# A change to a kernel

A Trainium2 kernel in Tile for eight cores. Each change is traced through the code before it is run; then its result is given, and at the end why.

## The inputs

From the reference program:

~~~python
D_MODEL = 2048
BATCH = 1
SEQ = 256
DEPTH = 1
N_META = 16
HEAD_DIM = 64
RWKV_HEADS = 16
RWKV_WIDTH = RWKV_HEADS * HEAD_DIM
FOX_HEADS = 16
FOX_WIDTH = FOX_HEADS * HEAD_DIM
DECAY_LORA = 96
AAA_LORA = 96
GATE_LORA = 256
D_FF = -(-8 * D_MODEL // (3 * 256)) * 256
Q_BLOCK = 128
RMS_EPS = 1e-6
GN_EPS = 64e-5
ATTN_SCALE = HEAD_DIM ** -0.5
RWKV_SPLITS = (RWKV_WIDTH, 2 * RWKV_WIDTH, 3 * RWKV_WIDTH,
               3 * RWKV_WIDTH + DECAY_LORA, 3 * RWKV_WIDTH + DECAY_LORA + AAA_LORA)
RWKV_COLS = 3 * RWKV_WIDTH + DECAY_LORA + AAA_LORA + GATE_LORA
FOX_SPLITS = (FOX_WIDTH, 2 * FOX_WIDTH, 3 * FOX_WIDTH)
FOX_COLS = 3 * FOX_WIDTH + FOX_HEADS
N_IN = RWKV_COLS + FOX_COLS + 2 * D_MODEL
kernel_name = 'hybrid_rwkv7_fox_meta_gated_block'
F32 = jnp.float32
_drawn_inputs = setup_float32
def setup_float32(seed: int = 0) -> dict:
    key = jax.random.key(0)
    ks = jax.random.split(key, 24)
    nrm = lambda k, shape, scale: jax.random.normal(k, shape, F32) * scale
    Dp = DEPTH
    return {
        'x': nrm(ks[0], (BATCH, SEQ, D_MODEL), 1.0),
        'meta_tokens': nrm(ks[1], (N_META, D_MODEL), 1.0),
        'norm1_g': 1.0 + nrm(ks[2], (Dp, D_MODEL), 0.05),
        'w_in': nrm(ks[3], (Dp, D_MODEL, N_IN), D_MODEL ** -0.5),
        'rwkv_mu': jax.random.uniform(ks[4], (Dp, RWKV_COLS), F32, 0.0, 1.0),
        'rwkv_w0': jax.random.uniform(ks[5], (Dp, RWKV_WIDTH), F32, -5.0, -1.0),
        'rwkv_w2': nrm(ks[6], (Dp, DECAY_LORA, RWKV_WIDTH), 0.5 * DECAY_LORA ** -0.5),
        'rwkv_a0': nrm(ks[7], (Dp, RWKV_WIDTH), 0.1),
        'rwkv_a2': nrm(ks[8], (Dp, AAA_LORA, RWKV_WIDTH), 0.5 * AAA_LORA ** -0.5),
        'rwkv_g2': nrm(ks[9], (Dp, GATE_LORA, RWKV_WIDTH), GATE_LORA ** -0.5),
        'rwkv_k_k': 0.85 + nrm(ks[10], (Dp, RWKV_WIDTH), 0.05),
        'rwkv_k_a': 1.0 + nrm(ks[11], (Dp, RWKV_WIDTH), 0.05),
        'rwkv_r_k': nrm(ks[12], (Dp, RWKV_HEADS, HEAD_DIM), 0.1),
        'rwkv_gn_w': 1.0 + nrm(ks[13], (Dp, RWKV_WIDTH), 0.05),
        'rwkv_gn_b': nrm(ks[14], (Dp, RWKV_WIDTH), 0.01),
        'fox_q_norm_g': 1.0 + nrm(ks[15], (Dp, HEAD_DIM), 0.05),
        'fox_k_norm_g': 1.0 + nrm(ks[16], (Dp, HEAD_DIM), 0.05),
        'fox_f_bias': jax.random.uniform(ks[17], (Dp, FOX_HEADS), F32, 1.0, 4.0),
        'w_branch_a': nrm(ks[18], (Dp, RWKV_WIDTH, D_MODEL), RWKV_WIDTH ** -0.5),
        'w_branch_b': nrm(ks[19], (Dp, FOX_WIDTH, D_MODEL), FOX_WIDTH ** -0.5),
        'w_o': nrm(ks[20], (Dp, D_MODEL, D_MODEL), D_MODEL ** -0.5),
        'norm2_g': 1.0 + nrm(ks[21], (Dp, D_MODEL), 0.05),
        'w_gate_up': nrm(ks[22], (Dp, D_MODEL, 2 * D_FF), D_MODEL ** -0.5),
        'w_down': nrm(ks[23], (Dp, D_FF, D_MODEL), D_FF ** -0.5),
    }
def setup_float32(seed=0):
    import zlib
    import numpy as np
    out = dict(_drawn_inputs(seed))
    spreads = {}
    factors = {'rwkv_w2': 6.449,
     'rwkv_a0': 4.238,
     'rwkv_k_k': 21.54,
     'rwkv_k_a': 3.464,
     'rwkv_gn_w': 3.502,
     'rwkv_gn_b': 28.693,
     'fox_q_norm_g': 7.979,
     'fox_k_norm_g': 5.95}
    for name, (base, spread) in spreads.items():
        noise = np.random.default_rng([zlib.crc32(name.encode()), seed]).standard_normal(out[name].shape)
        drawn = base * np.exp(spread * noise) if base else spread * noise
        out[name] = __import__('jax').numpy.asarray(drawn.astype(out[name].dtype))
    for name, factor in factors.items():
        out[name] = (out[name] * factor).astype(out[name].dtype)
    return out
def setup_inputs():
    return {k: jnp.asarray(v).astype(jnp.bfloat16) for k, v in setup_float32(0).items()}
~~~

## The kernel

This version passes the check below. Parts that the changes do not touch are left out, as marked.

~~~python
import ml_dtypes
import numpy as np
import concourse.bass as bass
from concourse import mybir
BF = mybir.dt.bfloat16
HF = mybir.dt.float16
F32 = mybir.dt.float32
ACT = mybir.ActivationFunctionType
ALU = mybir.AluOpType
AX = mybir.AxisListType
GROUPS = [list(range(8))]
ALL = ("core_a", "core_b", "hbm")
D = 2048
L = 272
KD = 16
DFF = 5632
FH = 704
C_R, C_K, C_V, C_LORA = 0, 1024, 2048, 3072
C_FQ, C_FK, C_FV, C_F, C_G = 3520, 4544, 5568, 6592, 6608
EXPC = float(np.exp(-0.5)) * 0.5
SEG = [(0, 16, 0), (16, 128, 17), (144, 128, 146)]
def input_shard_spec():
    return {
        "rwkv_w0": (None, ALL), "rwkv_w2": (None, None, ALL), "rwkv_a0": (None, ALL),
        "rwkv_a2": (None, None, ALL), "rwkv_g2": (None, None, ALL), "rwkv_k_k": (None, ALL),
        "rwkv_k_a": (None, ALL), "rwkv_r_k": (None, ALL, None), "rwkv_gn_w": (None, ALL),
        "rwkv_gn_b": (None, ALL), "w_branch_a": (None, None, ALL), "w_branch_b": (None, None, ALL),
        "w_o": (None, None, ALL), "norm2_g": (None, ALL), "w_down": (None, None, ALL),
        "x": (None, ALL, None),
    }
# ... lines 31 to 45 left out
def kernel(tc, ins, outs):
    nc = tc.nc
    pid = nc.partition_id()
    win = ins["w_in"]
    ctab = nc.inline_tensor(_consts().astype(ml_dtypes.bfloat16), name="ctab")
    sel = np.zeros((8, 128, 2, 128), np.float32)
    for c in range(8):
# ... lines 53 to 57 left out
    with ExitStack() as es:
# ... lines 59 to 64 left out
        def T(name, shape, dt=BF):
            return sb.tile(shape, dt, name=name)
        TP = T
        def PZ(shape=(128, 272), dt=F32):
            return psz.tile(list(shape), dt, name="z")
        def PW(shape=(128, 512), dt=F32):
            return psw.tile(list(shape), dt, name="w")
        def PM(shape=(128, 512), dt=F32):
            return psm.tile(list(shape), dt, name="m")
        def PT(shape=(128, 512), dt=F32):
            return pst.tile(list(shape), dt, name="t")
        mm = nc.tensor.matmul
        V, A, G = nc.vector, nc.scalar, nc.gpsimd
        LNEXP, TANH = "natural_log_exp_and_others", "exp_and_others"
# ... lines 79 to 81 left out
        def nosync(i, before):
            tc.add_manual_dep(i.ins, before.ins.name, mybir.DependencyInfo(
                mybir.DependencyClass.NoSync, mybir.DependencyReason.DATA), reason="table order")
        def rsqrt(out, in_, scale=1.0, eps=None, behind=None):
            n = in_.shape[0]
            if eps is None:
                ln = A.activation(out, in_, ACT.Ln, scale=scale)
            else:
                ln = A.activation(out, in_, ACT.Ln, scale=scale, bias=epst[0:n, eps:eps + 1])
            if behind is not None:
                nosync(ln, behind)
            return A.activation(out, out, ACT.Exp, scale=-0.5)
        e2 = tc.sbuf_pool(name="e2", bufs=1)
        e2_ = e2.__enter__()
        def T2(name, shape, dt=BF):
            return e2_.tile(shape, dt, name=name)
        wt = {n: T2(n, [128, KD, c]) for n, c in [("w_lora", 80), ("w_k", 128), ("w_r", 128), ("w_v", 128), ("w_fq", 128),
                                                  ("w_fk", 128), ("w_fv", 128), ("w_ga", 256), ("w_gb", 256)]}
        xT = T2("xT", [128, KD, L])
        wp = tc.sbuf_pool(name="wkv", bufs=1, reuse_waits="tile")
        wp_ = wp.__enter__()
        def T(name, shape, dt=BF):
            return wp_.tile(shape, dt, name=name)
        def after(dma, trig):
            tc.add_manual_dep(dma.ins, trig.ins.name, mybir.DependencyInfo(
                mybir.DependencyClass.Sync, mybir.DependencyReason.SCHED_ONLY), reason="send first")
        es.enter_context(tc.manual_schedule(engines={mybir.EngineType.SP, mybir.EngineType.PE}))
        front = tc.manual_schedule(engines={mybir.EngineType.Activation, mybir.EngineType.DVE})
        front.__enter__()
        def warm(n):
            p = PM((128, 256))
            for i in range(n):
                mm(p[:], ident, cb[:, 0:256], start=True, stop=True)
        xs, xm = T("xs", [128, 512]), T("xm", [128, 256])
        vecg = T("vecg", [16, 128])
        cb = TP("cb", [128, 13 * 128])
        nc.sync.dma_start(out=xs[:], in_=ins["x"][0, :, :].rearrange("t (q f) -> (t q) f", q=4))
        nc.scalar.dma_start(out=cb[:, 0:4 * 128], in_=ctab[:, 0:4 * 128])
        nc.scalar.dma_start(out=vecg[:], in_=ins["norm1_g"][0, :].rearrange("(k p) -> k p", p=128))
        nc.scalar.dma_start(out=xm[:], in_=ins["meta_tokens"].rearrange("t (q f) -> (t q) f", q=8))
        A.preload_act_table_set(LNEXP)
        (ident, bd4, bd8, bd1, bdm, cen, neg, up_s, up_i, lo_d, up_d, lo_n,
         ones) = [cb[:, 128 * j:128 * (j + 1)] for j in range(13)]
        def wload(name, c0, n, k0=0, k1=KD):
            t = wt[name]
            d = nc.sync.dma_start(out=t[:, k0:k1, :], in_=win[0, :, bass.ds(c0, n)].rearrange("(k p) m -> p k m", p=128)[:, k0:k1, :])
            return t, d
        vecA, vecB, vec = T("vecA", [4, 128]), T("vecB", [5, 128]), T("vec", [7, 128])
        V.memset(vecA[:], 0.0)
        V.memset(vecB[:], 0.0)
        V.memset(vec[:], 0.0)
        mu = ins["rwkv_mu"]
        lp7 = pid % 7
        w_lora = wt["w_lora"]
        nc.sync.dma_start(out=w_lora[:, :, 0:64], in_=win[0, :, bass.ds(lp7 * 64 + C_LORA, 64)].rearrange("(k p) m -> p k m", p=128))
        nc.sync.dma_start(out=w_lora[:, :, 64:80], in_=win[0, :, C_F:C_F + 16].rearrange("(k p) m -> p k m", p=128))
        nc.sync.dma_start(out=cb[:, 4 * 128:], in_=ctab[:, 4 * 128:])
        nc.sync.dma_start(out=vecA[0:3, :], in_=mu[0, 0:3072].rearrange("(j c) -> j c", j=3)[:, bass.ds(pid * 128, 128)])
        nc.sync.dma_start(out=vecA[3:4, 0:64], in_=mu[0:1, bass.ds(lp7 * 64 + 3072, 64)])
        def vload(j, n):
            t, r = (vecB, j - 3) if j < 7 else (vec, j - 7)
            nc.sync.dma_start(out=t[r:r + 1, :], in_=ins[n][0:1, :])
        vload(3, "rwkv_w0")
        vload(4, "rwkv_a0")
        vload(5, "rwkv_k_k")
        vload(6, "rwkv_k_a")
        nc.sync.dma_start(out=vecB[4:5, 64:80], in_=ins["fox_f_bias"][0:1, :])
        w2, a2, g2 = T("w2", [64, 2, 128]), T("a2", [64, 2, 128]), T("g2", [128, 2, 128])
        for t in (w2, a2):
# ... lines 151 to 157 left out
        V.memset(kpd[:], 0.0)
        dd = T("dd", [128, 275], F32)
        G.memset(dd[:], 0.0)
        chl = TP("chl", [128, L])
        G.memset(chl[:], 0.0)
        xA = TP("xA", [128, 8, 512])
        loA = TP("loA", [64, 8, L])
        yaA, ybA = TP("yaA", [128, 8, 256]), TP("ybA", [128, 8, 256])
        h2A = TP("h2A", [128, 2, 8, 256])
        xoc = TP("xoc", [32, 8, 256])
        ssA = TP("ssA", [8, 256], F32)
        mgA = [xA[:].rearrange("p r f -> p (r f)")[:, 2048 * b:2048 * b + 2048].rearrange("p (r f) -> p r f", r=8) for b in range(2)]
        col = tc.collective(replica_groups=GROUPS, shared_outs=[t[:] for t in [xA, loA, xoc, yaA, ybA, h2A, ssA]], sems=10)
        cc = col.__enter__()
        sems = iter(cc.sems)
        def gather(out, in_, pattern="R p f -> S p R f"):
            s = next(sems)
            inc = cc.remote_dma_broadcast_einops(out, in_, remote_sem=s, repeat=pattern)
            t = cc.last_trigger
            cc.wait_inc(s, inc, acquire=[out])
            return t
        bdf = T("bdf", [128, 2, 128], F32)
        V.tensor_copy(bdf[:].rearrange("p a b -> p (a b)"), cb[:, 128:384])
        ss = T("ss", [128, 2], F32)
        junk = T("junk", [128, 512])
        junk2 = T("junk2", [128, 256])
        rs = T("rs", [128, 2], F32)
        mine = T("mine", [128, KD, 32])
        g1x = T("g1x", [128, KD, 32], F32)
        rsb = T("rsb", [128, 32], F32)
        pxt = PW((128, 4, 32, 4), BF)
        for j in range(4):
            nc.tensor.transpose(pxt[:, j, :, :].rearrange("p t q -> p (t q)"), xs[:, 128 * j:128 * j + 128], ident)
        V.scalar_tensor_tensor(junk[:], xs[:], 1.0, xs[:], ALU.mult, ALU.mult, accum_out=ss[:, 0:1])
        g1 = T("g1", [128, 16], F32)
        pg1 = PT((128, 16), BF)
        nc.tensor.transpose(pg1[:], vecg[:], ident[0:16, 0:16])
        V.tensor_copy(g1[:], pg1[:])
        gq = g1x[:].rearrange("p (q j) t -> p j t q", q=4)
        gq4 = g1[:].rearrange("p (q j o) -> p j o q", j=4, o=1)
        for j in (0, 2):
            V.tensor_tensor(gq[:, j:j + 2], pxt[:, j:j + 2], gq4[:, j:j + 2].to_broadcast([128, 2, 32, 4]), ALU.mult)
        A.activation(junk2[:], xm[:], ACT.Square, accum_out=ss[:, 1:2])
        pss_ = PW((128, 32))
        mm(pss_[:], ss[:, 0:1].to_broadcast([128, 128]), bdf[:, 0, 0:128:4], start=True, stop=True)
        rsqrt(rsb[:], pss_[:], 1.0, 0)
        mine_i = V.tensor_tensor(mine[:], g1x[:], rsb[:].rearrange("p (o t) -> p o t", o=1).to_broadcast([128, KD, 32]), ALU.mult)
        pss_ = PW((128, 1))
        mm(pss_[:], bdf[:, 1, :], ss[:, 1:2], start=True, stop=True)
        rsqrt(rs[:, 1:2], pss_[:], 1.0, 0)
        warm(6)
        xmn = T("xmn", [128, 256])
        A.preload_act_table_set(TANH)
        V.tensor_scalar(xmn[:], xm[:], rs[:, 1:2], None, ALU.mult)
        gather(xA[:], mine[:].rearrange("p k t -> p (k t)"))
        pxm = PW((128, 2, 16, 8), BF)
        for j in range(2):
            lt = nc.tensor.transpose(pxm[:, j, :, :].rearrange("p t q -> p (t q)"), xmn[:, 128 * j:128 * j + 128], ident)
        V.tensor_copy(idh[:], ident)
        V.tensor_tensor(xT[:, :, 0:16].rearrange("p (q j) t -> p j t q", q=8), pxm[:],
                        g1[:].rearrange("p (q j o) -> p j o q", j=2, o=1).to_broadcast([128, 2, 16, 8]), ALU.mult)
        warm(18)
        for i in range(8):
            o_ = xT[:, 2 * i:2 * i + 2, 16:272].rearrange("p k (r t) -> p k r t", r=8)
            i_ = xA[:].rearrange("p r (k t) -> p k r t", t=32)[:, 2 * i:2 * i + 2, :, :]
            if i in (2, 5):
                A.activation(o_, i_, ACT.Copy)
            else:
                V.tensor_copy(o_, i_)
        w_k, d = wload("w_k", pid * 128 + C_K, 128)
        after(d, mine_i)
        nc.sync.dma_start(out=w2[:, 0, :], in_=ins["rwkv_w2"][0, 0:64, :])
        nc.sync.dma_start(out=w2[0:32, 1, :], in_=ins["rwkv_w2"][0, 64:96, :])
        nc.sync.dma_start(out=a2[32:64, 0, :], in_=ins["rwkv_a2"][0, 0:32, :])
        nc.sync.dma_start(out=a2[:, 1, :], in_=ins["rwkv_a2"][0, 32:96, :])
        w_r, _ = wload("w_r", pid * 128 + C_R, 128, 0, 8)
        def proj(w, c0, m, t0=0, t1=L):
            p = PZ((m, t1 - t0))
            for k in range(KD):
                mm(p[:], w[:, k, c0:c0 + m], xT[:, k, t0:t1], start=(k == 0), stop=(k == KD - 1))
            return p
        def shifted(name, w, c0, m, j, out=None, p=None, dve=False):
            p = (proj(w, c0, m) if p is None else p)[0:m, :]
            t = T(name, [m, L], F32)
            if dve:
                V.tensor_scalar(t[:], p[:], om[0:m, j:j + 1], None, ALU.mult)
            else:
                A.activation(t[:], p[:], ACT.Copy, scale=om[0:m, j:j + 1])
            o_ = t if out is None else out
            fin_i = V.scalar_tensor_tensor(o_[:, 1:L], p[:, 0:L - 1], svA[0:m, j:j + 1], t[:, 1:L], ALU.mult, ALU.add)
            if out is not None:
                G.tensor_copy(out[:, 0:1], t[:, 0:1])
                return fin_i
            return t
        zlb = T("zlb", [64, L])
        plf = PZ((80, L))
        for k in range(KD):
            mm(plf[:], w_lora[:, k, :], xT[:, k, :], start=(k == 0), stop=(k == KD - 1))
            if k == 9:
                pvA = PT((128, 4), BF)
                nc.tensor.transpose(pvA[:], vecA[:], ident[0:4, 0:4])
                svA = T("svA", [128, 4], F32)
                V.tensor_copy(svA[:], pvA[:])
                om = T("om", [128, 4], F32)
                om_i = V.tensor_scalar(om[:], svA[:], -1.0, 1.0, ALU.mult, ALU.add)
        zl_i = shifted("zl", w_lora, 0, 64, 3, zlb, plf)
        gather(loA[:], zlb[:])
        fs = slice(64, 80)
        fraw, fa = T("fraw", [128, L], F32), T("fa", [128, L], F32)
        fmin = fraw
        V.tensor_copy(fraw[fs, :], plf[64:80, :])
        w_r, d = wload("w_r", pid * 128 + C_R, 128, 8, KD)
        after(d, zl_i)
        w_v, d = wload("w_v", pid * 128 + C_V, 128)
        nc.sync.dma_start(out=vec[5:6, 0:64], in_=ins["fox_q_norm_g"][0:1, :])
        nc.sync.dma_start(out=vec[6:7, 0:64], in_=ins["fox_k_norm_g"][0:1, :])
        nc.sync.dma_start(out=vec[2:3, :], in_=ins["rwkv_r_k"].rearrange("a h n -> a (h n)"))
        nc.sync.dma_start(out=vec[3:5, :], in_=ins["norm2_g"][0, :].rearrange("(k p) -> k p", p=128))
        vload(7, "rwkv_gn_w")
        vload(8, "rwkv_gn_b")
        w_fq, _ = wload("w_fq", pid * 128 + C_FQ, 128)
        xr = TP("xr", [32, 8, 256])
        nc.sync.dma_start(out=xr[:], in_=ins["x"][0, :, :].rearrange("t (r c) -> t r c", r=8))
        w_fk, _ = wload("w_fk", pid * 128 + C_FK, 128)
        nc.sync.dma_start(out=g2[:], in_=ins["rwkv_g2"][0].rearrange("(r p) m -> p r m", p=128))
        w_fv, _ = wload("w_fv", pid * 128 + C_FV, 128)
        selt = TP("selt", [128, 2, 128])
        nc.sync.dma_start(out=selt[:], in_=seltab[bass.ds(pid, 1), :, :].rearrange("a p (h q) -> (a p) h q", h=2))
        w_ga, _ = wload("w_ga", pid * 256 + C_G, 256)
        w_gb, _ = wload("w_gb", pid * 256 + C_G + 2048, 256)
        wb = TP("wb", [128, 8, 256])
        nc.sync.dma_start(out=wb[:], in_=ins["w_branch_b"][0].rearrange("(k p) m -> p k m", p=128))
        wa = TP("wa", [128, 8, 256])
        nc.sync.dma_start(out=wa[:], in_=ins["w_branch_a"][0].rearrange("(k p) m -> p k m", p=128))
        wo = TP("wo", [128, KD, 256])
        nc.sync.dma_start(out=wo[:], in_=ins["w_o"][0].rearrange("(k p) m -> p k m", p=128))
        pk = proj(w_k, 0, 128)
        pvB = PT((128, 5), BF)
        nc.tensor.transpose(pvB[:], vecB[:], ident[0:5, 0:5])
        sv = TP("sv", [128, 16], F32)
        V.tensor_copy(sv[:, 3:7], pvB[:, 0:4])
        V.tensor_copy(sv[:, 14:15], pvB[:, 4:5])
        hv = T("hv", [128, 16], F32)
        V.tensor_scalar(hv[:, 3:7], sv[:, 3:7], 0.5, None, ALU.mult)
        V.tensor_scalar(hv[:, 7:8], sv[:, 5:6], -1.0, None, ALU.mult)
        zk = shifted("zk", w_k, 0, 128, 1, p=pk)
        def S(j, p0=0, p1=128):
            return sv[p0:p1, j:j + 1]
        omka = T("omka", [128, 1], F32)
        V.tensor_scalar(omka[:], S(6), -0.5, 1.0, ALU.mult, ALU.add)
        tw, tg = T("tw", [64, 2, L]), g1x[:].rearrange("p (a k) t -> p a (k t)", a=2)
        A.activation(tw[:], loA[:, 0:2, :], ACT.Tanh)
        sq = T("sq", [128, L])
        A.activation(sq[:], zk[:], ACT.Square, scale=S(5))
        pr = PZ((128, L))
        rn = T("rn", [128, L], F32)
        for k in range(KD):
            mm(pr[:], w_r[:, k, :], xT[:, k, :], start=(k == 0), stop=(k == KD - 1))
            if k == 7:
                pu = PW((128, L))
                for i in range(2):
                    mm(pu[:], w2[:, i, :], tw[:, i, :], start=(i == 0), stop=(i == 1))
                pa = PW((128, L))
                for i in range(2):
                    mm(pa[:], a2[:, i, :], loA[:, 1 + i, :], start=(i == 0), stop=(i == 1))
                pn = PW((128, L))
                mm(pn[:], bd1, sq[:], start=True, stop=True)
                V.tensor_scalar(rn[:], pn[:], 1e-24, None, ALU.max)
        sd = T("sd", [128, L], F32)
        A.activation(sd[:], pu[:], ACT.Tanh, scale=0.5, bias=hv[:, 3:4])
        sa = T("sa", [128, L], F32)
        A.activation(sa[:], pa[:], ACT.Tanh, scale=0.5, bias=hv[:, 4:5])
        pre6 = A.preload_act_table_set(LNEXP)
        zr = T("zr", [128, L], F32)
        A.activation(zr[:], pr[:], ACT.Copy, scale=om[:, 0:1])
        A.activation(rn[:], rn[:], ACT.Ln)
        V.tensor_scalar(dd[:, 1:17], sd[:, 0:16], 1.0, None, ALU.add)
        V.tensor_scalar(dd[:, 17:275].rearrange("p (c t) -> p c t", c=2)[:, :, 1:129],
                        sd[:, 16:272].rearrange("p (c t) -> p c t", c=2), 1.0, None, ALU.add)
        cum = T("cum", [128, 275], F32)
        V.tensor_tensor_scan(cum[:], rstm[:], dd[:], 0.0, ALU.mult, ALU.add)
        ag = T("ag", [128, L], F32)
        V.tensor_scalar(ag[:], sa[:], 0.5, 0.5, ALU.mult, ALU.add)
        c3 = cum[:, 17:275].rearrange("p (c t) -> p c t", c=2)
        cumr = T("cumr", [128, 275], F32)
        G.tensor_copy(cumr[:, 0:17], cum[:, 0:17])
        V.tensor_tensor(cumr[:, 17:275].rearrange("p (c t) -> p c t", c=2), c3,
                        c3[:, :, 64:65].to_broadcast([128, 2, 129]), ALU.subtract)
        G.tensor_tensor(ag[:], zk[:], ag[:], ALU.mult)
        V.scalar_tensor_tensor(zr[:, 1:L], pr[:, 0:L - 1], svA[:, 0:1], zr[:, 1:L], ALU.mult, ALU.add)
        Ep, Em = T("Ep", [128, 275], F32), T("Em", [128, 275], F32)
        A.activation(Ep[:], cumr[:], ACT.Exp, scale=-EXPC)
        A.activation(rn[:], rn[:], ACT.Exp, scale=-0.5)
        em_i = A.activation(Em[:], cumr[:], ACT.Exp, scale=EXPC)
        def E3(e, off):
            return e[:, 17:275].rearrange("p (c t) -> p c t", c=2)[:, :, off:off + 128]
        def X3(x, p=slice(0, 128)):
            return x[p, 16:272].rearrange("p (c t) -> p c t", c=2)
        arc, arm = T("arc", [128, 2, 2, 128]), T("arm", [128, 16])
        bt, kt = T("bt", [128, 272]), T("kt", [128, 272])
        kf, kb, zE, zEm = T("kf", [128, L], F32), T("kb", [128, L], F32), sd[:, 0:256].rearrange("p (c t) -> p c t", c=2), T("zEm", [128, 16], F32)
        G.tensor_tensor(arc[:, :, 1, :], X3(zr), E3(Ep, 1), ALU.mult)
        V.scalar_tensor_tensor(zE, X3(zk), hv[:, 7:8], E3(Ep, 0), ALU.mult, ALU.mult)
        for c, c0 in ((0, 0), (1, 144)):
            c1 = 144 + 128 * c
            V.scalar_tensor_tensor(kb[:, c0:c1], ag[:, c0:c1], S(5), rn[:, c0:c1], ALU.mult, ALU.mult)
            V.tensor_tensor(arc[:, c, 0, :], zE[:, c, :], rn[:, c1 - 128:c1], ALU.mult)
            bt_i = V.tensor_tensor(bt[:, c1 - 128:c1], kb[:, c1 - 128:c1], E3(Em, 1)[:, c, :], ALU.mult)
        warm(3)
        zv = T("zv", [128, L], F32)
        zvb = T("zvb", [128, L])
        fac = T("fac", [128, L], F32)
        A.activation(fac[:], sa[:], ACT.Identity, scale=hv[:, 6:7], bias=omka[:])
        G.tensor_tensor(kf[:], zk[:], fac[:], ALU.mult)
        G.tensor_tensor(X3(kt), X3(kf), E3(Em, 1), ALU.mult)
        btm, ktm = T("btm", [128, 16]), T("ktm", [128, 16])
        G.tensor_tensor(btm[:], kb[:, 0:16], Em[:, 1:17], ALU.mult)
        G.tensor_tensor(ktm[:], kf[:, 0:16], Em[:, 1:17], ALU.mult)
        gq = T("gq", [128, 1], F32)
        front.__exit__(None, None, None)
        s_ = next(sems)
        inc = cc.remote_dma_broadcast_einops(xoc[:], xr[:], remote_sem=s_, rearrange="R P S F -> S P R F")
        cc.wait_inc(s_, inc, acquire=[xoc[:]])
        qT = T("qT", [128, 256])
        ybt = TP("ybt", [128, 256])
# ... lines 383 to 386 left out
        def filler():
            def piece(w, c0, t0=0, t1=L):
                p = PZ((128, t1 - t0))
                for k in range(KD):
                    mm(p[:], w[:, k, c0:c0 + 128], xT[:, k, t0:t1], start=(k == 0), stop=(k == KD - 1))
                    yield p
            def squares(p):
                n = p.shape[1]
                s = wk.tile([128, L], BF, name="fsq")
                A.activation(s[:, 0:n], p[:], ACT.Square)
                c = wk.tile([128, L], F32, name="fpc")
                V.tensor_copy(c[:, 0:n], p[:])
                return s[:, 0:n], c
            def rstd(s):
                n = s.shape[1]
                pm = PZ((128, n))
                mm(pm[:], bdm, s, start=True, stop=True)
                r = wk.tile([128, L], F32, name="frs")
                marks["ln"] = rsqrt(r[:, 0:n], pm[:], 1.0, 0, pre6)
                return r
# ... lines 407 to 422 left out
            tv = zv
            nosync(A.activation(tv[:], p[:], ACT.Copy, scale=om[:, 2:3]), em_i)
            nosync(A.activation(zvb[:, 0:1], p[:, 0:1], ACT.Copy, scale=om[:, 2:3]), em_i)
            nosync(V.scalar_tensor_tensor(zvb[:, 1:L], p[:, 0:L - 1], svA[:, 2:3], tv[:, 1:L], ALU.mult, ALU.add), marks["late"])
            yield "stop"
            for p in piece(w_fq, 0, 16):
# ... lines 429 to 442 left out
            for h in range(2):
                ph = slice(64 * h, 64 * h + 64)
                V.scalar_tensor_tensor(kpd[ph, h, :], ck[ph, :], S(13, 64 * h, 64 * h + 64), r[ph, :], ALU.mult, ALU.mult)
            yield from fv_
            fb = sv[64:80, 14:15]
            nosync(A.activation(fa[fs, :], fraw[fs, :], ACT.Abs, bias=fb), marks["late"])
            nosync(G.tensor_scalar(fmin[fs, :], fraw[fs, :], fb, 0.0, ALU.add, ALU.min), marks["late"])
            A.activation(fa[fs, :], fa[fs, :], ACT.Exp, scale=-1.0)
            A.activation(fa[fs, :], fa[fs, :], ACT.Ln, bias=1.0)
            G.tensor_tensor(fmin[fs, :], fmin[fs, :], fa[fs, :], ALU.subtract)
            cc_ = fa
            V.tensor_tensor_scan(cc_[fs, :], rstm[fs, 1:2].to_broadcast([16, L]), fmin[fs, :], 0.0, ALU.mult, ALU.add)
            G.tensor_copy(chl[fs, :], cc_[fs, :])
            G.tensor_tensor(chl[96:112, :], cc_[fs, :], chl[fs, :], ALU.subtract)
            def gate(i, b=None):
                w = (w_ga, w_gb)[i // 2]
                ts = slice(0, 256) if b is None else slice(128 * b, 128 * b + 128)
                for p in piece(w, 128 * (i % 2), 16 + ts.start, 16 + ts.stop):
                    yield
                if "tanh" in marks:
                    tc.keep_in_program_order(A.activation(th[:, i, ts], p[:], ACT.Tanh, scale=0.5))
                else:
                    (V.tensor_copy if i % 2 else A.copy)(gz[:, i, ts], p[:])
                    marks["gz"].append((i, ts))
            pe = {}
            def scores(h, b):
                nk = 144 + 128 * b
                p = (PM if b else PT)((128, L))
                mm(p[:, 0:nk], qT[:, 128 * b:128 * b + 128], kpd[:, h, 0:nk], start=True, stop=False)
                mm(p[:, 0:nk], selt[:, h, :], chl[:, 0:nk], start=False, stop=False)
                mm(p[:, nk - 128:nk], ident, neg, start=False, stop=True)
                nmx, sm = T(f"nmx{h}{b}", [128, 1], F32), T(f"sm{h}{b}", [128, 1], F32)
                V.tensor_reduce(nmx[:], p[:, 0:nk], AX.X, ALU.max, negate=True)
                pe[h, b] = T(f"pe{h}{b}", [128, L])
                A.activation(pe[h, b][:, 0:nk], p[:, 0:nk], ACT.Exp, bias=nmx[:], accum_out=sm[:])
                V.reciprocal(sm[:], sm[:])
                V.tensor_scalar(pe[h, b][:, 0:nk], pe[h, b][:, 0:nk], sm[:], None, ALU.mult)
# ... lines 480 to 497 left out
            def apply(po, h, PTc0, PTc1, PTm):
                ph = slice(64 * h, 64 * h + 64)
                mm(po[ph, :], fvt[1][:, ph], PTc0[:], start=True, stop=False)
                mm(po[ph, 128:256], fvt[2][:, ph], PTc1[:], start=False, stop=False)
                mm(po[ph, :], fvt[0][:, ph], PTm[:], start=False, stop=True)
            def some(g, n):
                for _ in range(n):
                    if next(g, 1) == 1:
                        return
                    yield
# ... lines 508 to 537 left out
        def F(n):
            for _ in range(n):
                u = next(fill_, None)
                if isinstance(u, str):
                    return u
        def late_vectors():
            pv = PT((128, 7), BF)
            nc.tensor.transpose(pv[:], vec[:], ident[0:7, 0:7])
            A.activation(sv[:, 7:14], pv[:], ACT.Copy)
            nosync(V.tensor_copy(sv[64:128, 12:14], sv[0:64, 12:14]), marks["late"])
            V.tensor_scalar(gq[:], S(12), 0.125, None, ALU.mult)
# ... lines 549 to 551 left out
        def bcm(m):
            return m.rearrange("p (a f) -> p a f", a=1).to_broadcast([128, 2, 128])
        def half(c):
            H = (0, 1)
            def HT(n, shape=(128, 2, 128), dt=HF):
                return T(f"{n}_{c}", list(shape), dt)
# ... lines 558 to 585 left out
            def km(h):
                pK = PW((128, 2, 128))
                ph = slice(64 * h, 64 * h + 64)
                mm(pK[:].rearrange("p a t -> p (a t)"), kt[ph, sl], arc[ph, c, :, :].rearrange("p a t -> p (a t)"),
                   start=True, stop=True)
                V.tensor_tensor(KMs[c][:, h, :, :], pK[:], cb[:, 7 * 128:9 * 128].rearrange("p (m t) -> p m t", m=2), ALU.mult)
# ... lines 592 to 598 left out
            A.activation(AA4[:], p[:], ACT.Copy)
            def xstep(name, lhs, rhs, dt=HF, add=True):
                px = PW((128, 2, 128))
                for h in H:
                    mm(px[:, h, :], lhs[:, h, :], rhs[:, h, :], start=True, stop=True)
                o = HT(name, dt=dt)
                if add:
                    V.tensor_tensor(o[:], px[:], rhs[:], ALU.add)
                else:
                    V.tensor_copy(o[:], px[:])
                return o
            X2T = xstep("X2T", AA2[:, 0], X1T)
            km(1)
            RHS = HT("RHS", dt=BF)
            def tok_v():
                pt = PT((128, 2, 128), BF)
                nc.tensor.transpose(pt[:, 0, :], zvb[:, sl], ident)
                nc.tensor.transpose(pt[:, 1, :], arc[:, c, 0, :], ident)
                vt[c + 1] = T(f"vt{c + 1}", [128, 128])
                A.activation(vt[c + 1][:], pt[:, 0, :], ACT.Copy)
                A.activation(RHS[:, :, 0:64], pt[:, 1, :].rearrange("p (h d) -> p h d", h=2), ACT.Copy)
            def tok_k():
                pt = PT((128, 2, 128), BF)
                nc.tensor.transpose(pt[:, 0, :], bt[:, sl], ident)
                nc.tensor.transpose(pt[:, 1, :], kt[:, sl], ident)
                bk = T(f"bk{c}", [128, 2, 128])
                A.activation(bk[:], pt[:], ACT.Copy)
                btk[c + 1], ktk[c + 1] = bk[:, 0, :], bk[:, 1, :]
# ... lines 627 to 648 left out
            MM = HT("MM", (128, 2, 2, 128))
            A.activation(MM[:], p[:], ACT.Copy)
            R = xstep("R0", X4T, RHS, BF, False)
# ... lines 652 to 660 left out
            R = xstep("R1", MM[:, 1], R, BF)
# ... lines 662 to 669 left out
            R = xstep("R2", M2[:, 1], R, BF)
# ... lines 671 to 674 left out
        def meta():
            H = (0, 1)
            yield
            A1T, A1, XT = [T("m" + n, [16, 2, 16], HF) for n in ("A1T", "A1", "X1T")]
            AKT, RHS = T("mAKT", [16, 2, 16]), T("mRHS", [16, 2, 64])
            def b16(m):
                return m[0:16, 0:16].rearrange("p (a f) -> p a f", a=1).to_broadcast([16, 2, 16])
            for h in H:
                p = (PT if h else PM)((16, 3, 16))
                ph = slice(64 * h, 64 * h + 64)
                mm(p[:, 0, :], btm[ph, :], arm[ph, :], start=True, stop=True)
                mm(p[:, 1, :], arm[ph, :], btm[ph, :], start=True, stop=True)
                mm(p[:, 2, :], ktm[ph, :], arm[ph, :], start=True, stop=True)
                V.tensor_tensor(A1T[:, h, :], p[:, 0, :], up_s[0:16, 0:16], ALU.mult)
                V.tensor_tensor(A1[:, h, :], p[:, 1, :], lo_d[0:16, 0:16], ALU.mult)
                V.tensor_tensor(AKT[:, h, :], p[:, 2, :], up_s[0:16, 0:16], ALU.mult)
            V.tensor_tensor(XT[:], A1T[:], b16(idh[:]), ALU.add)
            yield
            m3 = T("m3", [16, 3, 128])
            pt = PT((16, 3, 128), BF)
            for i, src in enumerate((zvb, btm, ktm)):
                nc.tensor.transpose(pt[:, i, :], src[:, 0:16], ident)
            A.activation(m3[:], pt[:], ACT.Copy)
            vt[0], btk[0], ktk[0] = m3[:, 0, :], m3[:, 1, :], m3[:, 2, :]
            a, aT = A1, A1T
            for lev in range(4):
                p = PM((16, 3, 2, 16))
                if lev:
                    for h in H:
                        mm(p[:, 2, h, :], a[:, h, :], XT[:, h, :], start=True, stop=True)
                if lev < 3:
                    for h in H:
                        mm(p[:, 0, h, :], aT[:, h, :], a[:, h, :], start=True, stop=True)
                        mm(p[:, 1, h, :], a[:, h, :], aT[:, h, :], start=True, stop=True)
                    n = T(f"mAA{lev}", [16, 2, 2, 16], HF)
                    V.tensor_copy(n[:], p[:, 0:2])
                    a, aT = n[:, 0], n[:, 1]
                if lev:
                    n = T(f"mX{lev}", [16, 2, 16], HF)
                    V.tensor_tensor(n[:], p[:, 2], XT[:], ALU.add)
                    XT = n
                if lev == 2:
                    pR = PW((16, 2, 64))
                    for h in H:
                        mm(pR[:, h, :], AKT[:, h, :], vt[0][:, 64 * h:64 * h + 64], start=True, stop=True)
                    A.activation(RHS[:], pR[:], ACT.Copy)
                yield
            p = PM((16, 2, 64))
            for h in H:
                mm(p[:, h, :], XT[:, h, :], RHS[:, h, :], start=True, stop=True)
            A.activation(Rm[:], p[:], ACT.Copy)
            yield
        def terms():
            rk = T("rk", [128, 256])
            G.tensor_tensor(rk[:], zr[:, 16:], kf[:, 16:], ALU.mult)
            G.tensor_scalar(rk[:], rk[:], S(9), None, ALU.mult)
            pgs = T("pgs", [128, 256], F32)
            bon = T("bon", [128, 256], F32)
            pgw = T("pgw", [128, 256], F32)
            out_terms.extend([bon, pgw])
            yield
            for i in range(2):
                tc.keep_in_program_order(A.activation(tg[64 * i:64 * i + 64, :, :], loA[:, 3 + i:7:2, 16:], ACT.Exp, scale=-1.0))
                yield
            A.activation(tg, tg, ACT.Ln, bias=1.0)
            yield
            tgb = T("tgb", [128, 2, 256])
            A.activation(tgb[:], tg, ACT.Exp, scale=-1.0)
            yield
            pg = PT((128, 256))
            for i in range(2):
                mm(pg[:], g2[:, i, :], tgb[:, i, :], start=(i == 0), stop=(i == 1))
            A.activation(pgs[:], pg[:], ACT.Copy)
            yield
            pb = PT((128, 256))
            mm(pb[:], bd1, rk[:], start=True, stop=True)
            A.activation(bon[:], pb[:], ACT.Copy)
            G.tensor_tensor(bon[:], bon[:], zvb[:, 16:], ALU.mult)
            G.tensor_scalar(bon[:], bon[:], S(8), None, ALU.add)
            G.tensor_tensor(bon[:], bon[:], pgs[:], ALU.mult)
            G.tensor_scalar(pgw[:], pgs[:], S(7), None, ALU.mult)
        out_terms = []
        F(9)
        gens = [half(0), half(1), meta(), terms()]
        next(gens[0])
        F(3)
        next(gens[1])
        F(5)
        F(4)
        next(gens[2])
        next(gens[3])
        fills = [4, 4, 0, 0]
        while gens:
            keep = []
            for g, n in zip(gens, fills):
                if next(g, 1) is None:
                    F(n)
                    keep.append((g, n))
            gens, fills = [k[0] for k in keep], [k[1] for k in keep]
        bon, pgw = out_terms
        PH = [slice(0, 64), slice(64, 128)]
        esc = T("esc", [128, 2], F32)
        nosync(V.tensor_tensor(esc[:, 0:1], Ep[:, 16:17], Em[:, 17:18], ALU.mult), marks["late"])
        nosync(V.tensor_tensor(esc[:, 1:2], Ep[:, 145:146], Em[:, 146:147], ALU.mult), marks["late"])
        id2 = TP("id2", [32, 32])
        V.tensor_scalar(id2[:], ident[0:32, 0:32], 2.0, None, ALU.mult)
        S0 = [T("S00", [128, 64]), T("S01", [128, 64])]
        ya = TP("ya", [128, 256])
        GT = T("GT", [128, 64])
        Q = T("Q", [128, 2, 128])
        def qmix(c):
            pQ = PW((128, 128))
            for h, ph in enumerate(PH):
                mm(pQ[ph, :], R3[c][:, h, 0:64], RBTs[c][:, h, :], start=True, stop=True)
            V.tensor_tensor(Q[:, c, :], pQ[:], arc[:, c, 1, :], ALU.add)
        def outs_(c):
            cs = slice(128 * c, 128 * c + 128)
            pY = PW((128, 128))
            for h, ph in enumerate(PH):
# ... lines 794 to 803 left out
            sqy = T(f"sqy{c}", [128, 128])
            A.activation(sqy[:], pc[:], ACT.Square)
            cpg = T(f"cpg{c}", [128, 128], F32)
            V.tensor_tensor(cpg[:], pc[:], pgw[:, cs], ALU.mult)
# ... lines 808 to 812 left out
            V.tensor_tensor(cpg[:], cpg[:], rgn[:], ALU.mult)
            marks["ya"] = V.tensor_tensor(ya[:, cs], cpg[:], bon[:, cs], ALU.add)
            yield
        pG = PW((128, 64))
        for h, ph in enumerate(PH):
            mm(pG[ph, :], R3[0][:, h, 0:64], btk[1][:, ph], start=True, stop=True)
        for h, ph in enumerate(PH):
            V.tensor_tensor(GT[ph, :], pG[ph, :], ident[ph, ph], ALU.add)
        pS = PW((128, 64))
        for h, ph in enumerate(PH):
# ... lines 823 to 846 left out
        rgn_i, ya_i = marks["rgn"], marks["ya"]
        gather(yaA[:], ya[:])
        while "fox" not in marks:
            F(1)
        yb_i = marks["yb"]
        gather(ybA[:], ybt[:])
        pre = tc.keep_in_program_order(A.preload_act_table_set(TANH))
        nosync(pre, rgn_i)
        nosync(pre, marks["ln"])
        marks["tanh"] = True
        for i, ts in marks["gz"]:
            tc.keep_in_program_order(A.activation(th[:, i, ts], gz[:, i, ts], ACT.Tanh, scale=0.5))
        while F(1) != "g3":
            pass
# ... lines 861 to 863 left out
        def TL(name, shape, dt=BF):
            return lp.tile(shape, dt, name=name)
        T = TL
        wg = [TL(f"wg{i}", [128, 4, 640]) for i in range(4)]
        wgu6 = TL("wgu6", [128, KD, 128])
        hdA = [TL(f"hdA{i}", [128, 8, 256]) for i in range(5)] + [TL("hdA5", [128, 8, 256])]
        fin0 = TL("fin0", [128, 8, 256])
# ... lines 871 to 877 left out
        for w, off in ((wg, 0), (wu, DFF)):
            for i in range(4):
                for a, b in ([(0, 4)] if off == 0 or i < 3 else [(0, 2), (2, 4)]):
                    late.append((w[i][:, a:b], gu[:, 4 * i + a:4 * i + b, bass.ds(pid * FH + off, 640)]))
        late.append((wgu6[:, :, 0:64], gu[:, :, bass.ds(pid * FH + 640, 64)]))
        late.append((wgu6[:, :, 64:128], gu[:, :, bass.ds(pid * FH + DFF + 640, 64)]))
        for i in range(5):
            late.append((wd[:, i, :, :], dn[128 * i:128 * i + 128]))
# ... lines 886 to 889 left out
        def flow(n, trig=None):
            for _ in range(n):
                o_, i_ = next(late)
                d = nc.sync.dma_start(out=o_, in_=i_)
                if trig is not None:
                    after(d, trig)
                    trig = None
                if len(hist) >= 2:
                    after(d, hist[-2])
                hist.append(d)
# ... lines 900 to 904 left out
        TB = [slice(0, 128), slice(128, 256)]
        tt_ = {}
        def branch(i, b):
            w, y = ((wa, yaA), (wb, ybA))[i // 2]
            p = PW((128, 2, 128))
            for m in range(2):
                for k in range(8):
                    mm(p[:, m, :], w[:, k, 128 * m:128 * m + 128], y[:, k, TB[b]], start=(k == 0), stop=(k == 7))
            tt_[i, b] = T(f"t{i}{b}", [128, 2, 128], F32)
            V.scalar_tensor_tensor(tt_[i, b][:], th[:, i:i + 2, TB[b]], 1.0, p[:], ALU.add, ALU.mult)
        def merge(b):
            mg_i = V.tensor_tensor(mg[b][:], tt_[0, b][:], tt_[2, b][:], ALU.add)
            if b:
                flow(1, mg_i)
            gather(mgA[b], mg[b][:].rearrange("p m t -> p (m t)"))
# ... lines 920 to 953 left out
        def sumsq(b):
            for m in range(2):
                mm(pss[:, TB[b]], ones[:, 0:1], sq2[:, m, TB[b]], start=(m == 0), stop=(m == 1))
        def residual(b):
            for m in range(2):
                nc.tensor.transpose(pht[:, b, 128 * m:128 * m + 128], h2[:, m, TB[b]], idf[:])
# ... lines 960 to 964 left out
        def ffn_mm(p, w, c0, b):
            for k in range(KD):
                wk_ = w[k // 4][:, k % 4, c0:c0 + 128] if w is not wgu6 else w[:, k, c0:c0 + 128]
                o_, i_ = (p[:].rearrange("p (b t) -> p b t", b=2), hb[:, k // 2, k % 2]) if b is None else (p[:, TB[b]], hb[:, k // 2, k % 2, b])
                mm(o_, wk_, i_, start=(k == 0), stop=(k == KD - 1))
        def act_hidden(hd, pgt, pup, m, u0):
            g = wk.tile([128, 256], F32, name="gg")
            u = wk.tile([128, 256], F32, name="uu")
            t = wk.tile([128, 256], F32, name="tt")
            V.tensor_tensor(g[0:m, :], pgt, rst2[0:m, :], ALU.mult)
            A.activation(t[0:m, :], g[0:m, :], ACT.Tanh, scale=0.5)
            V.tensor_tensor(u[0:m, :], pup, rst2[u0:u0 + m, :], ALU.mult)
            V.scalar_tensor_tensor(t[0:m, :], t[0:m, :], 1.0, g[0:m, :], ALU.add, ALU.mult)
            V.tensor_tensor(hd, t[0:m, :], u[0:m, :], ALU.mult)
# ... lines 979 to 1004 left out
        sems = iter(cc.sems)
        ORD = (0, 1, 2, 3, 5, 4)
# ... lines 1007 to 1023 left out
        def down(b, c0, c1):
            po = PW((128, c1 - c0))
            for i in ORD:
                for r in range(8 if i < 5 else 4):
                    w, h = (wd[:, i, r, c0:c1], hdA[i][:, r]) if i < 5 else (wd6[:, r, c0:c1], hdA[i][:, 2 * r])
                    mm(po[:], h[:, TB[b]], w, start=(i == 0 and r == 0), stop=(i == 4 and r == 7))
            ob = T(f"ob{b}{c0}", [128, c1 - c0])
            V.scalar_tensor_tensor(ob[:], po[:], 0.5, h2t[:, b, c0:c1], ALU.mult, ALU.add)
            gather(fin[b][:, :, c0:c1], ob[:])
# ... lines 1033 to 1037 left out
~~~

## The check

Each version is built for the chip and then run in the instruction-level simulator with its race detector on. The run must end, and the outputs must be finite and agree with the reference within bounds. A version can fail by a data race, a semaphore race, a deadlock, NaN or inf, wrong values, a read of memory that it has not written, or a refusal by the build. The simulator fills memory that was never written with NaN and refuses most reads of bytes that still belong to an earlier tile. Tile gives a tile its slot at its first write; tiles of one tag take their slots in the order in which the code first writes them, while other ready work may be reordered; a deadlock over slots is found when the kernel is built.

## Change 1, to the kernel above

~~~diff
--- before.py
+++ after.py
@@ -135,7 +135,7 @@
         w_lora = wt["w_lora"]
         nc.sync.dma_start(out=w_lora[:, :, 0:64], in_=win[0, :, bass.ds(lp7 * 64 + C_LORA, 64)].rearrange("(k p) m -> p k m", p=128))
         nc.sync.dma_start(out=w_lora[:, :, 64:80], in_=win[0, :, C_F:C_F + 16].rearrange("(k p) m -> p k m", p=128))
-        nc.sync.dma_start(out=cb[:, 4 * 128:], in_=ctab[:, 4 * 128:])
+        wload("w_k", pid * 128 + C_K, 128, 0, 4)
         nc.sync.dma_start(out=vecA[0:3, :], in_=mu[0, 0:3072].rearrange("(j c) -> j c", j=3)[:, bass.ds(pid * 128, 128)])
         nc.sync.dma_start(out=vecA[3:4, 0:64], in_=mu[0:1, bass.ds(lp7 * 64 + 3072, 64)])
         def vload(j, n):
@@ -167,7 +167,7 @@
         xoc = TP("xoc", [32, 8, 256])
         ssA = TP("ssA", [8, 256], F32)
         mgA = [xA[:].rearrange("p r f -> p (r f)")[:, 2048 * b:2048 * b + 2048].rearrange("p (r f) -> p r f", r=8) for b in range(2)]
-        col = tc.collective(replica_groups=GROUPS, shared_outs=[t[:] for t in [xA, loA, xoc, yaA, ybA, h2A, ssA]], sems=10)
+        col = tc.collective(replica_groups=GROUPS, shared_outs=[t[:] for t in [xA, loA, xoc, yaA, ybA, h2A, ssA]], sems=11)
         cc = col.__enter__()
         sems = iter(cc.sems)
         def gather(out, in_, pattern="R p f -> S p R f"):
@@ -201,7 +201,10 @@
         pss_ = PW((128, 32))
         mm(pss_[:], ss[:, 0:1].to_broadcast([128, 128]), bdf[:, 0, 0:128:4], start=True, stop=True)
         rsqrt(rsb[:], pss_[:], 1.0, 0)
-        mine_i = V.tensor_tensor(mine[:], g1x[:], rsb[:].rearrange("p (o t) -> p o t", o=1).to_broadcast([128, KD, 32]), ALU.mult)
+        for j in range(2):
+            ks = slice(8 * j, 8 * j + 8)
+            mine_i = V.tensor_tensor(mine[:, ks], g1x[:, ks], rsb[:].rearrange("p (o t) -> p o t", o=1).to_broadcast([128, 8, 32]), ALU.mult)
+            gather(xA[:, :, 256 * j:256 * j + 256], mine[:, ks].rearrange("p k t -> p (k t)"))
         pss_ = PW((128, 1))
         mm(pss_[:], bdf[:, 1, :], ss[:, 1:2], start=True, stop=True)
         rsqrt(rs[:, 1:2], pss_[:], 1.0, 0)
@@ -209,14 +212,13 @@
         xmn = T("xmn", [128, 256])
         A.preload_act_table_set(TANH)
         V.tensor_scalar(xmn[:], xm[:], rs[:, 1:2], None, ALU.mult)
-        gather(xA[:], mine[:].rearrange("p k t -> p (k t)"))
         pxm = PW((128, 2, 16, 8), BF)
         for j in range(2):
             lt = nc.tensor.transpose(pxm[:, j, :, :].rearrange("p t q -> p (t q)"), xmn[:, 128 * j:128 * j + 128], ident)
         V.tensor_copy(idh[:], ident)
         V.tensor_tensor(xT[:, :, 0:16].rearrange("p (q j) t -> p j t q", q=8), pxm[:],
                         g1[:].rearrange("p (q j o) -> p j o q", j=2, o=1).to_broadcast([128, 2, 16, 8]), ALU.mult)
-        warm(18)
+        warm(10)
         for i in range(8):
             o_ = xT[:, 2 * i:2 * i + 2, 16:272].rearrange("p k (r t) -> p k r t", r=8)
             i_ = xA[:].rearrange("p r (k t) -> p k r t", t=32)[:, 2 * i:2 * i + 2, :, :]
@@ -224,13 +226,13 @@
                 A.activation(o_, i_, ACT.Copy)
             else:
                 V.tensor_copy(o_, i_)
-        w_k, d = wload("w_k", pid * 128 + C_K, 128)
+        w_k, d = wload("w_k", pid * 128 + C_K, 128, 4, KD)
         after(d, mine_i)
         nc.sync.dma_start(out=w2[:, 0, :], in_=ins["rwkv_w2"][0, 0:64, :])
         nc.sync.dma_start(out=w2[0:32, 1, :], in_=ins["rwkv_w2"][0, 64:96, :])
         nc.sync.dma_start(out=a2[32:64, 0, :], in_=ins["rwkv_a2"][0, 0:32, :])
         nc.sync.dma_start(out=a2[:, 1, :], in_=ins["rwkv_a2"][0, 32:96, :])
-        w_r, _ = wload("w_r", pid * 128 + C_R, 128, 0, 8)
+        w_r, _ = wload("w_r", pid * 128 + C_R, 128, 0, 4)
         def proj(w, c0, m, t0=0, t1=L):
             p = PZ((m, t1 - t0))
             for k in range(KD):
@@ -266,7 +268,7 @@
         fraw, fa = T("fraw", [128, L], F32), T("fa", [128, L], F32)
         fmin = fraw
         V.tensor_copy(fraw[fs, :], plf[64:80, :])
-        w_r, d = wload("w_r", pid * 128 + C_R, 128, 8, KD)
+        w_r, d = wload("w_r", pid * 128 + C_R, 128, 4, KD)
         after(d, zl_i)
         w_v, d = wload("w_v", pid * 128 + C_V, 128)
         nc.sync.dma_start(out=vec[5:6, 0:64], in_=ins["fox_q_norm_g"][0:1, :])
@@ -275,9 +277,12 @@
         nc.sync.dma_start(out=vec[3:5, :], in_=ins["norm2_g"][0, :].rearrange("(k p) -> k p", p=128))
         vload(7, "rwkv_gn_w")
         vload(8, "rwkv_gn_b")
+        nc.sync.dma_start(out=cb[:, 7 * 128:12 * 128], in_=ctab[:, 7 * 128:12 * 128])
         w_fq, _ = wload("w_fq", pid * 128 + C_FQ, 128)
         xr = TP("xr", [32, 8, 256])
         nc.sync.dma_start(out=xr[:], in_=ins["x"][0, :, :].rearrange("t (r c) -> t r c", r=8))
+        nc.sync.dma_start(out=cb[:, 4 * 128:7 * 128], in_=ctab[:, 4 * 128:7 * 128])
+        nc.sync.dma_start(out=cb[:, 12 * 128:], in_=ctab[:, 12 * 128:])
         w_fk, _ = wload("w_fk", pid * 128 + C_FK, 128)
         nc.sync.dma_start(out=g2[:], in_=ins["rwkv_g2"][0].rearrange("(r p) m -> p r m", p=128))
         w_fv, _ = wload("w_fv", pid * 128 + C_FV, 128)
@@ -300,55 +305,54 @@
         hv = T("hv", [128, 16], F32)
         V.tensor_scalar(hv[:, 3:7], sv[:, 3:7], 0.5, None, ALU.mult)
         V.tensor_scalar(hv[:, 7:8], sv[:, 5:6], -1.0, None, ALU.mult)
-        zk = shifted("zk", w_k, 0, 128, 1, p=pk)
         def S(j, p0=0, p1=128):
             return sv[p0:p1, j:j + 1]
         omka = T("omka", [128, 1], F32)
         V.tensor_scalar(omka[:], S(6), -0.5, 1.0, ALU.mult, ALU.add)
         tw, tg = T("tw", [64, 2, L]), g1x[:].rearrange("p (a k) t -> p a (k t)", a=2)
         A.activation(tw[:], loA[:, 0:2, :], ACT.Tanh)
+        zk = shifted("zk", w_k, 0, 128, 1, p=pk)
         sq = T("sq", [128, L])
-        A.activation(sq[:], zk[:], ACT.Square, scale=S(5))
         pr = PZ((128, L))
         rn = T("rn", [128, L], F32)
         for k in range(KD):
             mm(pr[:], w_r[:, k, :], xT[:, k, :], start=(k == 0), stop=(k == KD - 1))
-            if k == 7:
+            if k == 3:
                 pu = PW((128, L))
                 for i in range(2):
                     mm(pu[:], w2[:, i, :], tw[:, i, :], start=(i == 0), stop=(i == 1))
+                sd = T("sd", [128, L], F32)
+                A.activation(sd[:], pu[:], ACT.Tanh, scale=0.5, bias=hv[:, 3:4])
+                A.activation(sq[:], zk[:], ACT.Square, scale=S(5))
                 pa = PW((128, L))
                 for i in range(2):
                     mm(pa[:], a2[:, i, :], loA[:, 1 + i, :], start=(i == 0), stop=(i == 1))
                 pn = PW((128, L))
                 mm(pn[:], bd1, sq[:], start=True, stop=True)
-                V.tensor_scalar(rn[:], pn[:], 1e-24, None, ALU.max)
-        sd = T("sd", [128, L], F32)
-        A.activation(sd[:], pu[:], ACT.Tanh, scale=0.5, bias=hv[:, 3:4])
         sa = T("sa", [128, L], F32)
         A.activation(sa[:], pa[:], ACT.Tanh, scale=0.5, bias=hv[:, 4:5])
         pre6 = A.preload_act_table_set(LNEXP)
-        zr = T("zr", [128, L], F32)
-        A.activation(zr[:], pr[:], ACT.Copy, scale=om[:, 0:1])
-        A.activation(rn[:], rn[:], ACT.Ln)
         V.tensor_scalar(dd[:, 1:17], sd[:, 0:16], 1.0, None, ALU.add)
         V.tensor_scalar(dd[:, 17:275].rearrange("p (c t) -> p c t", c=2)[:, :, 1:129],
                         sd[:, 16:272].rearrange("p (c t) -> p c t", c=2), 1.0, None, ALU.add)
         cum = T("cum", [128, 275], F32)
         V.tensor_tensor_scan(cum[:], rstm[:], dd[:], 0.0, ALU.mult, ALU.add)
-        ag = T("ag", [128, L], F32)
-        V.tensor_scalar(ag[:], sa[:], 0.5, 0.5, ALU.mult, ALU.add)
+        V.tensor_scalar(rn[:], pn[:], 1e-24, None, ALU.max)
+        A.activation(rn[:], rn[:], ACT.Ln)
         c3 = cum[:, 17:275].rearrange("p (c t) -> p c t", c=2)
         cumr = T("cumr", [128, 275], F32)
         G.tensor_copy(cumr[:, 0:17], cum[:, 0:17])
         V.tensor_tensor(cumr[:, 17:275].rearrange("p (c t) -> p c t", c=2), c3,
                         c3[:, :, 64:65].to_broadcast([128, 2, 129]), ALU.subtract)
+        ag = T("ag", [128, L], F32)
+        V.tensor_scalar(ag[:], sa[:], 0.5, 0.5, ALU.mult, ALU.add)
         G.tensor_tensor(ag[:], zk[:], ag[:], ALU.mult)
-        V.scalar_tensor_tensor(zr[:, 1:L], pr[:, 0:L - 1], svA[:, 0:1], zr[:, 1:L], ALU.mult, ALU.add)
         Ep, Em = T("Ep", [128, 275], F32), T("Em", [128, 275], F32)
         A.activation(Ep[:], cumr[:], ACT.Exp, scale=-EXPC)
         A.activation(rn[:], rn[:], ACT.Exp, scale=-0.5)
         em_i = A.activation(Em[:], cumr[:], ACT.Exp, scale=EXPC)
+        zr = T("zr", [128, L], F32)
+        A.activation(zr[:], pr[:], ACT.Copy, scale=om[:, 0:1])
         def E3(e, off):
             return e[:, 17:275].rearrange("p (c t) -> p c t", c=2)[:, :, off:off + 128]
         def X3(x, p=slice(0, 128)):
@@ -356,13 +360,16 @@
         arc, arm = T("arc", [128, 2, 2, 128]), T("arm", [128, 16])
         bt, kt = T("bt", [128, 272]), T("kt", [128, 272])
         kf, kb, zE, zEm = T("kf", [128, L], F32), T("kb", [128, L], F32), sd[:, 0:256].rearrange("p (c t) -> p c t", c=2), T("zEm", [128, 16], F32)
-        G.tensor_tensor(arc[:, :, 1, :], X3(zr), E3(Ep, 1), ALU.mult)
         V.scalar_tensor_tensor(zE, X3(zk), hv[:, 7:8], E3(Ep, 0), ALU.mult, ALU.mult)
         for c, c0 in ((0, 0), (1, 144)):
             c1 = 144 + 128 * c
             V.scalar_tensor_tensor(kb[:, c0:c1], ag[:, c0:c1], S(5), rn[:, c0:c1], ALU.mult, ALU.mult)
             V.tensor_tensor(arc[:, c, 0, :], zE[:, c, :], rn[:, c1 - 128:c1], ALU.mult)
             bt_i = V.tensor_tensor(bt[:, c1 - 128:c1], kb[:, c1 - 128:c1], E3(Em, 1)[:, c, :], ALU.mult)
+            if c == 0:
+                V.scalar_tensor_tensor(zr[:, 1:L], pr[:, 0:L - 1], svA[:, 0:1], zr[:, 1:L], ALU.mult, ALU.add)
+                for e in range(2):
+                    G.tensor_tensor(arc[:, e, 1, :], zr[:, 16 + 128 * e:144 + 128 * e], E3(Ep, 1)[:, e, :], ALU.mult)
         warm(3)
         zv = T("zv", [128, L], F32)
         zvb = T("zvb", [128, L])
@@ -754,13 +761,11 @@
             G.tensor_tensor(bon[:], bon[:], pgs[:], ALU.mult)
             G.tensor_scalar(pgw[:], pgs[:], S(7), None, ALU.mult)
         out_terms = []
-        F(9)
         gens = [half(0), half(1), meta(), terms()]
         next(gens[0])
-        F(3)
+        F(4)
         next(gens[1])
-        F(5)
-        F(4)
+        F(13)
         next(gens[2])
         next(gens[3])
         fills = [4, 4, 0, 0]
~~~

### Trace

**Step 1. The diff, hunk by hunk.**
- SP: the `cb[:, 512:]` load gives way to `wload("w_k", ..., 0, 4)`.
- Collective: `sems` 10 to 11.
- `mine` is formed in two halves of eight k, each gathered into `xA[:, :, 256*j:256*j+256]`. The old gather goes, and `warm(18)` becomes `warm(10)`.
- `w_k` late load covers k 4:16. `w_r` splits at 4 instead of 8.
- `cb` blocks 7:12, 4:7 and 12 load around `w_fq` and `xr`.
- Front: `zk` moves after `tw`; `sd` and `sq` go inside the `pr` loop at `k == 3`; the `rn` max, `ag`, `zr` and the `arc[..., 1, :]` product move later, the last as two G instructions.
- Fill: `F(9)`, `F(3)`, `F(5)`, `F(4)` become `F(4)`, `F(13)`.

**Step 2. Does anything read `cb[:, 512:]` before its new load?** Block order is `ident` 0, `bd4` 1, `bd8` 2, `bd1` 3, `bdm` 4, `cen` 5, `neg` 6, `up_s` 7, through `ones` 12. Printed early readers are `warm` (`cb[:, 0:256]`), the `bdf` copy (128:384), `ident`, and `bd1` in `pn` (384:512). All lie in the ACT-queue load of 0:512. Blocks 4 and up are read in `rstd`, `scores`, `km`, `meta` and `sumsq`, among others, all after the new loads in program order. The three pieces 896:1536, 512:896 and 1536:1664 cover 512:1664 with no hole. Lines 151 to 157 are hidden, so a use there cannot be excluded from print.

**Step 3. Weight pieces.** `w_k` gets k 0:4 early and 4:16 late; `w_r` gets 0:4 and 4:16. These are disjoint and complete. `wload` and `wt` exist before the new call. `mm(pr[:], w_r[:, k, :], ...)` at k = 0, 3, 4 and 15 follows both loads in program order, so Tile has a writer to wait on for each. On the SP queue, the 4:16 load of `w_r` waits on `zl_i`, which needs `w_lora`, `xT` and `vecA`, all loaded earlier. No SP instruction waits on a later one.

**Step 4. The split gather: shapes.** For j = 0, `ks` is 0:8 and `mine[:, 0:8]` flattens to [128, 256]; the target is `xA[:, :, 0:256]`, [128, 8, 256]. For j = 1, k 8:16 goes to 256:512. The reader takes f = 32k + t: i = 0 reads 0:64, i = 3 reads 192:256, i = 4 starts at 256, i = 7 ends at 512. Column meaning is unchanged. A strided target is legal for this call, since `down` passes `fin[b][:, :, c0:c1]` in the same way. The `g1x` slice and the broadcast are both [128, 8, 32], and j = 0 and j = 2 of the `gq` loop fill all of `g1x` before.

**Step 5. Could the two arrivals fill each other's count?** The Trainium skill's DMA page warns that two DMAs in flight on one semaphore can satisfy a wait early. Here `s = next(sems)` hands each gather its own, and each `wait_inc(s, inc, acquire=[out])` acquires only its half. One extra gather against one extra semaphore keeps the iterator from running out. Each core can send half 0 with no wait on half 1, and a wait on half 0 needs only others' half 0, so no ring of cores forms. `after(d, mine_i)` binds to the second half, which is later in DVE order than the first.

**Step 6. Is there a cycle among ACT, PE and DVE, which are in written order?** PE: `pk`, `pvB`, `pr` k 0..3, `pu`, `pa`, `pn`, `pr` k 4..15. ACT: `tw`, `zk` copy, `sd`, `sq`, `sa`, table load, Ln of `rn`, the three Exps, `zr` copy. `pu` needs `tw`; `sd` needs `pu`; `sq` needs the DVE finish of `zk`, which needs only `pk`; `pn` needs `sq`; `sa` needs `pa`. DVE: `zk`, `dd` (needs `sd`), scan, `rn` max (needs `pn`), `cumr`, `ag` (needs `sa`). Ln needs the max. Each edge points to something already reachable. With even two `psw` slots, `pn` takes `pu`'s after `sd`, which stands ahead of `sq` on ACT, so that closes as well.

**Step 7. PSUM life of `pr`.** It is now read by the `zr` copy after `em_i` and by DVE at `c == 0`. The next PZ tile comes from the filler. A PE wait there is for ACT and DVE instructions that, of PE's work, need only what stands earlier (`pk`, `pu`, `pa`, `pn` and `pr` among it). DVE at `c == 0` waits on the `zr` copy, which waits on nothing later from DVE. The G additions read `zr`, `Ep` and `arc`, all SBUF, so the rule that GpSimd cannot touch PSUM holds.

**Step 8. Values in the moved front.** `X3(zr)` is 16:272; the two G pieces read 16:144 and 144:272 against `E3(Ep, 1)[:, 0]` and `[:, 1]`: the same elements. `zr` column 0 comes from the ACT copy, columns 1: from DVE, both before G in program order. `zE` overwrites `sd[:, 0:256]` only after both `dd` reads, on the same queue. Tanh, Square, Tanh stay under the TANH set, and Ln and Exp follow `pre6`; Square and Copy are used under either set. `S` is defined before `sq`; `om`, `svA` and `hv` are written earlier.

**Step 9. Does the fill arithmetic still deliver `zvb`?** `piece` yields once per k. If the hidden part yields once per k of `w_v`, that is 16 units, and `"stop"` is the 17th. Before: 9 + 3 + 5 = 17, then 4 units more. Now: 4 + 13 = 17. The same total reaches the same point, so `zvb` precedes `next(gens[2])`. The second half began at unit 12 before and begins at 4 now, both short of the `zvb` write.

**Step 10. The four dropped units.** `terms` reads `S(9)` before its first yield, so `late_vectors()` must already have run. Its call site is not printed. If it sat within the first four units of `w_fq`, `sv[:, 9:10]` would be read unwritten; if at or before `"stop"`, or at lines 549 to 551, nothing changes. Likewise a hidden `half` opening could use a name set in the first nine units. The print decides neither; no printed line shows a failure. Later consumption adapts through `while "fox" not in marks` and `while F(1) != "g3"`.

**Step 11. Weighing.** No fault follows from the printed lines. The riskiest new access is the second remote write into `xA`, closed by its own `next(sems)` and the half-wide `acquire=[out]`. The remaining doubt is the unseen call of `late_vectors`, which would give a read of unwritten memory. The forecast is a pass.

Verdict before the run: it passes the check (chance of passing: 79 in 100).

### Result

The version passed the check.

## Why change 1 passed

A near version read memory that it had not written, or went out of bounds:

~~~text
concourse.bass_interp.WorkerFailure: Worker process crashed during simulation: 1 (exit code 1), 5 (exit code 1), 7 (exit code 1), 8 (exit code 1)
Worker 1 raised RuntimeError: Attempt to read data for sbuf tensor sq_362 (id: 65) accessed memory that's uninitialized
(The other workers' errors are in this exception's `raised`, and on stderr.)
~~~

From that version to this one:

~~~diff
--- before.py
+++ after.py
@@ -322,4 +322,7 @@
                 for i in range(2):
                     mm(pu[:], w2[:, i, :], tw[:, i, :], start=(i == 0), stop=(i == 1))
+                sd = T("sd", [128, L], F32)
+                A.activation(sd[:], pu[:], ACT.Tanh, scale=0.5, bias=hv[:, 3:4])
+                A.activation(sq[:], zk[:], ACT.Square, scale=S(5))
                 pa = PW((128, L))
                 for i in range(2):
@@ -327,7 +330,4 @@
                 pn = PW((128, L))
                 mm(pn[:], bd1, sq[:], start=True, stop=True)
-        sd = T("sd", [128, L], F32)
-        A.activation(sd[:], pu[:], ACT.Tanh, scale=0.5, bias=hv[:, 3:4])
-        A.activation(sq[:], zk[:], ACT.Square, scale=S(5))
         sa = T("sa", [128, L], F32)
         A.activation(sa[:], pa[:], ACT.Tanh, scale=0.5, bias=hv[:, 4:5])
~~~

The change moves the `sq` Square off its place ahead of the `pr` loop and puts it inside that loop. The easiest break was there: `mm(pn[:], bd1, sq[:], start=True, stop=True)` reads `sq` in that loop at `k == 3`. What keeps it right is `A.activation(sq[:], zk[:], ACT.Square, scale=S(5))`, written in the same `if k == 3:` body ahead of that matmul, so Tile records a write and makes PE wait for it.

The near version differs by moving that Square, and `sd`, behind the loop. There the matmul into `pn` is traced, and on PE's kept order issued, before any write of `sq`; no earlier writer exists for it to wait on. The message names tensor `sq_362` as uninitialized, which fits that read; the instruction itself is not named, but the printed code shows no other reader of `sq`.

The rule comes from the code and the message: Tile's dependency runs from the accesses in written order, so a read traced before its tile's first write gets no wait.

The rest holds too: ACT order `tw`, `zk`, `sd`, `sq`, `sa` meets PE order `pu`, `pa`, `pn` without a ring, and each half gather of `xA` has its own semaphore from `next(sems)`.

On a chip. No chip run of this version is shown, and a pass in the simulator leaves that open.

The trace in hindsight. The forecast was right. Step 6 decided it: "`pn` needs `sq`", with `sq` on ACT ahead of it, is the edge whose loss broke the near version. It treated the edge as a deadlock question, though, and did not say that the Square is written before the reading matmul, which is what the near run tests.

A sentence in step 6 and one in step 7 are false in detail, and neither bears on the result. Step 6 says that the DVE finish of `zk` needs only `pk`: it also reads `svA` and ACT's copy into `t`, which stands ahead of `sq` on ACT. Step 7 lists `arc` among what the G instructions read: they read `zr` and `Ep` and write `arc`. Recounted: the `cb` pieces 512:896, 896:1536 and 1536:1664 are complete; 9 + 3 + 5 = 17 and 4 + 13 = 17, with 4 units dropped.

Steps 2, 9 and 10 rested on left-out lines. The pass settles, for this simulator, the doubts in steps 2 and 10: no hidden early use of the later `cb` blocks failed, and `S(9)` was written in time.

To carry over. When a change moves a producer into or around an unrolled loop in Tile, check that its write is written before the first read inside that loop, since a read traced before its tile's first write has no writer to wait for.
